# A change to a kernel

A Trainium2 kernel in raw Bass. Each change is traced through the code before it is run; then its result is given, and at the end why.

## The inputs

From the reference program:

~~~python
D_MODEL = 1024
BATCH = 1
SEQ = 512
DEPTH = 2
HEAD_DIM = 64
N_ATTN_HEADS = 8
ATTN_WIDTH = N_ATTN_HEADS * HEAD_DIM
DILATED_PATTERNS = ((128, 1), (512, 4), (2048, 16))
ROPE_THETA = 10000.0
NEG_INF = -1e30
N_DELTA_HEADS = 4
DELTA_DK = 128
DELTA_DV = 128
DELTA_K_WIDTH = N_DELTA_HEADS * DELTA_DK
DELTA_V_WIDTH = N_DELTA_HEADS * DELTA_DV
DELTA_CONV = 4
DELTA_CHUNK = 64
MIX_WIDTH = ATTN_WIDTH + DELTA_V_WIDTH
IN_COLS = 3 * ATTN_WIDTH + 2 * DELTA_K_WIDTH + 2 * DELTA_V_WIDTH + 2 * N_DELTA_HEADS
D_FF = 2816
FFN_CONV = 3
EPS = 1e-6
CHUNK = 64
POOL_WIDTH = D_MODEL // 2
POOL_WINDOWS = (2, 4, 8, 16)
N_POOL_GROUPS = len(POOL_WINDOWS)
POOL_GROUP = POOL_WIDTH // N_POOL_GROUPS
ATTN_WIDTH_2 = D_MODEL - POOL_WIDTH
N_HEADS = ATTN_WIDTH_2 // HEAD_DIM
ROPE_DIM = HEAD_DIM // 4
ROPE_THETA_2 = 500000.0
IDX_HEADS = 8
IDX_DIM = 64
IDX_ROPE_DIM = IDX_DIM // 4
TOPK_MAX = 256
Q_BLOCK = 64
D_FF_2 = 4 * D_MODEL
IN_WIDTH = sum(SPLITS)
def setup_inputs(seed=0):
    out = dict(first_inputs(seed))
    for name, value in second_inputs(seed + 1).items():
        if name != "x":
            out[name + "_2"] = value
    return out
def setup_inputs(seed=0):
    import zlib
    import numpy as np
    out = dict(_drawn_inputs(seed))
    spreads = {}
    factors = {'ffn_conv_b': 3.306,
     'g_pre_mix_2': 3.429,
     'pool_scale_2': 4.934,
     'g_post_mix_2': 4.716,
     'g_pre_ffn_2': 4.478,
     'g_post_ffn_2': 5.022}
    for name, (base, spread) in spreads.items():
        noise = np.random.default_rng([zlib.crc32(name.encode()), seed]).standard_normal(out[name].shape)
        drawn = base * np.exp(spread * noise) if base else spread * noise
        out[name] = __import__('jax').numpy.asarray(drawn.astype(out[name].dtype))
    for name, factor in factors.items():
        out[name] = (out[name] * factor).astype(out[name].dtype)
    return out
~~~

## The kernel

This version passes the check below. Parts that the changes do not touch are left out, as marked.

~~~python
from contextlib import ExitStack
import math
import numpy as np
import concourse.bass as bass
from concourse import mybir
F32 = mybir.dt.float32
F32R = mybir.dt.float32r
I32 = mybir.dt.int32
ALU = mybir.AluOpType
ACT = mybir.ActivationFunctionType
AX_X = mybir.AxisListType.X
P = 128
S = 512
D = 1024
KD = D // P
NT = S // P
LAYERS = 2
EPS = 1e-6
NEG = -1e30
REMOVED = -3e38
H1 = 8
HD = 64
HN = 4
CH = 64
NCH = S // CH
FF1 = 2816
NJ = FF1 // P
DCONV, FCONV = 4, 3
TOPK = 128
FF2 = 4096
NH2 = FF2 // P
HCH = 16
FCHUNKS = NH2 // HCH
U_IN = (28, 22)
POOL_U = 5
# ... lines 36 to 43 stand in the diff
SQ_NORM = ((0, 28), (0, 16))
SQ_OUT = ((20, 36), (8, 24))
ROOT, EXP, LOG, SILU = "sqrt_and_others", "exp_and_others", "natural_log", "silu_and_others"
SLOTS = 2 * 4 * NT + 3
# ... lines 48 to 59 left out
    second = []
# ... lines 61 to 66 left out
for _kind, _a, _k in ORDER:
# ... lines 68 to 76 left out
    return EVENT_OF["pre", t, k]
# ... lines 78 to 94 stand in the diff
         ("cos1", S), ("sin1", S), ("count", S), ("turn1", P), ("turn2", P),
         ("upto", P), ("even", 1), ("odd", 1), ("causal", P), ("level", 6 * P), ("icnt", 16)]
CAT, _o = {}, 0
for _n, _w in CONST:
# ... lines 99 to 106 left out
    at, o = {}, 0
    for n, w in table:
        at[n] = (o, w)
# ... lines 110 to 156 left out
        self.sem = ctx.enter_context(nc.semaphore(name))
        self.per, self.credit = per, credit
    def at(self, w, k):
        return self.credit + (LAYERS * self.per[0] if w.b else 0) + w.L * self.per[w.b] + k
class Where:
    def __init__(self, b, L):
        self.b, self.L = b, L
def build(nc, d):
    ctx = ExitStack()
    with ctx:
        def sb(name, shape, dt, c=ctx):
            return c.enter_context(nc.sbuf_tensor(name, shape, dt))
        def signal(name, first, second, credit=0):
            return Signal(ctx, nc, name, (first, second), credit)
# ... lines 171 to 176 left out
        hH = sb("hH", [P, KD, S], F32R)
        hL = sb("hL", [P, KD, S], F32R)
        raw = sb("raw", [P, 2, KD * P], F32)
        wH = sb("wH", [P, 2, KD * P], F32R)
        wL = sb("wL", [P, 2, KD * P], F32R)
        sq = sb("sq", [P, 2, S], F32)
        piece = sb("piece", [P, 2, S], F32)
# ... lines 184 to 214 left out
        with ExitStack() as share:
            mT2 = sb("mT2", [P, KD, S], F32, share)
            hidH2 = sb("hidH2", [P, HCH, S], F32R, share)
            hidL2 = sb("hidL2", [P, HCH, S], F32R, share)
# ... lines 219 to 231 stand in the diff
            pdL = sb("pdL", [P, 4, S], F32R, share)
# ... lines 233 to 235 left out
            pt2 = sb("pt2", [P, 2, S], F32, share)
# ... lines 237 to 242 stand in the diff
        DB = bank[0:3]
# ... lines 244 to 249 stand in the diff
        def prm(w, name, a, b):
            o = (PA2 if w.b else PA1)[name][0]
            return par[:, o + a:o + b]
        def prmd(w, name, i):
            return par[:, bass.ds(i + (PA2 if w.b else PA1)[name][0], 1)]
        loaded = [signal(f"loaded{s}", 16 * U1 // 2, 16 * U2 // 2) for s in range(2)]
        w_hi = signal("w_hi", U1, U2, 2)
        w_lo = signal("w_lo", U1, U2, 2)
        unit_done = signal("unit_done", U1, U2, 2)
        acc_free = [signal(f"acc_free{b}", GROUPS[0] // 2, (GROUPS[1] + 1 - b) // 2, 1) for b in range(2)]
        piece_ready = signal("piece_ready", *PIECES)
        piece_hi = signal("piece_hi", *PIECES)
        piece_lo = signal("piece_lo", *PIECES, 2)
# ... lines 263 to 283 left out
        turned = signal("turned", 12, 17)
# ... lines 285 to 291 stand in the diff
        pv_done = signal("pv_done", 32, 32)
        oa_read = signal("oa_read", 32, 32)
        tro_done = signal("tro_done", 16, 16)
# ... lines 295 to 317 left out
        glu_in = signal("glu_in", 2 * NJ, 0)
# ... lines 319 to 326 stand in the diff
        const_rest = ctx.enter_context(nc.semaphore("const_rest"))
# ... lines 328 to 332 left out
        def heads(ap):
# ... lines 334 to 344 left out
        def tile4(a, t):
# ... lines 346 to 352 stand in the diff
            o = P * (i * (i + 1) // 2)
            return bias2[:, o:o + P * (i + 1)]
        def att_step(n):
            return n // 2 % 4, n // 8, n % 2
        def att_place(w, i, dst):
            f0 = ATT[w.b][7]
            return dst[:, f0:f0 + 4, i * P:i * P + P]
# ... lines 360 to 373 left out
        DSTAT = bank[3:7]
# ... lines 375 to 385 left out
        def turn_of(b, u):
            if b == 0:
# ... lines 388 to 394 stand in the diff
        block = ctx.enter_context(nc.Block())
        @block.sync
        def _(sp):
            sp.dma_start(const[:, 0:CONST_FIRST], d["const"][:, 0:CONST_FIRST]).then_inc(const_in, 16)
# ... lines 399 to 405 stand in the diff
                sp.dma_start(x[:, 2 * q:2 * q + 2, :], d["x"][:, 2 * q:2 * q + 2, :]).then_inc(x_in[q], 16)
            sp.dma_start(const[:, CONST_FIRST:CONST_W], d["const"][:, CONST_FIRST:CONST_W]).then_inc(const_rest, 16)
# ... lines 408 to 419 stand in the diff
            sp.dma_start(d["out"], x[:, :, :]).then_inc(stored, 16)
            sp.wait_ge(stored, 16)
            for s in range(2):
                sp.wait_ge(loaded[s].sem, loaded[s].at(Where(1, LAYERS), 16))
            sp.wait_ge(par_loaded.sem, par_loaded.at(Where(1, LAYERS), 16))
        @block.gpsimd
        def _(pool):
            for ring in (w_lo, piece_lo):
                pool.nop().then_inc(ring.sem, ring.credit)
            def w_low(w, i2, s):
                pool.wait_ge(w_hi.sem, w_hi.at(w, 2 * i2 + s + 1))
                pool.wait_ge(unit_done.sem, unit_done.at(w, 2 * i2 + s - 1))
                pool.tensor_tensor(wL[:, s, :], raw[:, s, :], wH[:, s, :].bitcast(F32),
# ... lines 433 to 438 stand in the diff
            def layer_params(w):
                pool.wait_ge(par_in.sem, par_in.at(w, 1))
                pool.wait_ge(h_low.sem, h_low.at(w, KD))
                pool.dma_start(par_next[:, :], d["par"][w.L + (w.b * LAYERS + 1)]).then_inc(par_loaded.sem, 16)
# ... lines 443 to 455 left out
            for L in range(LAYERS):
# ... lines 457 to 486 left out
                with pool.Fori(0, 12) as i:
                    for s in range(2):
                        next_low(w, 40 + i, s)
            for L in range(LAYERS):
# ... lines 491 to 515 stand in the diff
                            next_low(w, 15 + 16 * c + i, s)
                            piece_low(w, N_HID2 + HCH * c + i * 2 + s, s, hidL2[:, bass.ds(i * 2 + s, 1), :],
                                      hidH2[:, bass.ds(i * 2 + s, 1), :])
# ... lines 519 to 522 left out
        def _(act):
            for ring in (w_hi, unit_done, *acc_free, sq_used, sc_read, turn_done, ix_used):
                act.nop().then_inc(ring.sem, ring.credit)
            def w_high(w, i2, s):
# ... lines 527 to 532 stand in the diff
                act.preload_act_table_set(name)
            def unit_wait(w, i2, s):
                act.wait_ge(unit_done.sem, unit_done.at(w, 2 * i2 + s + 1))
            def piece_high(w, n, s, dst, shape=lambda ap: ap):
                act.wait_ge(piece_ready.sem, piece_ready.at(w, n + 1))
                act.activation(dst, shape(piece[:, s, :]), ACT.Copy).then_inc(piece_hi.sem, 1)
            def square(w, r, s, src):
                act.wait_ge(sq_used.sem, sq_used.at(w, r - 1))
                act.activation(sq[:, s, :], src, ACT.Square).then_inc(sq_ready.sem, 1)
# ... lines 542 to 566 left out
            def turn_input(w, j, i2, s, bank_i, a2, scale):
                unit_wait(w, i2, s)
                act.wait_ge(turn_done.sem, turn_done.at(w, j - 1))
                act.activation(turn_src(w.b, j), ACC[bank_i][:, :], ACT.Copy,
                               scale=scale).then_inc(acc_free[bank_i].sem, 1)
# ... lines 572 to 581 stand in the diff
                    act.wait_ge(pt_done.sem, pt_done.at(w, m + 1))
                    if m >= 2:
# ... lines 584 to 592 stand in the diff
                act.activation(MT[w.b][:, k, :], ACC[bank_i][:, :], ACT.Copy)
                act.drain().then_inc(acc_free[bank_i].sem, 1)
# ... lines 595 to 613 left out
            for L in range(LAYERS):
# ... lines 615 to 729 left out
                next_high(w, 51, 1)
# ... lines 731 to 760 stand in the diff
                for c in range(FCHUNKS):
# ... lines 762 to 768 stand in the diff
                                           ACT.Square).then_inc(piece_hi.sem, 1)
                            next_high(w, i + 15 + 16 * c, s)
                    for k in range(KD):
                        bk = (49 + k) % 2
                        next_high(w, k + 23 + 16 * c, 0)
                        unit_wait(w, k + 23 + 16 * c, 1)
# ... lines 775 to 781 stand in the diff
                output_root(w, 1)
                next_high(w, 46, 1)
        @block.vector
        def _(dve):
            def new_piece(w, n):
                dve.wait_ge(piece_lo.sem, piece_lo.at(w, n - 1))
            def low(w, half, k):
# ... lines 789 to 815 left out
            def sum_output(w, half, of_bank=None):
                r0 = SQ_OUT[w.b][half]
                for k in range(KD):
                    if of_bank:
                        of_bank(k)
                    if 1 <= k < KD - 1:
                        dve.wait_ge(sq_ready.sem, sq_ready.at(w, r0 + k + 1))
                        first = sq[:, 0, :] if k == 1 else SQ_SUM[w.b][:, :]
                        dve.tensor_tensor(SQ_SUM[w.b][:, :], first, sq[:, k % 2, :],
                                          ALU.add).then_inc(sq_used.sem, 2 if k == 1 else 1)
                        dve.drain()
                dve.drain().then_inc(sq_summed.sem, 1)
# ... lines 828 to 861 left out
            def attention(w, n):
                q, k, v, sc, pt, ao, st, _, n0 = ATT[w.b]
                if n < 32:
                    wd = P * (att_step(n)[1] + 1)
                    c = n % 4
                    dve.wait_ge(sc_done.sem, sc_done.at(w, n + 1))
                    if n >= 2:
# ... lines 869 to 889 stand in the diff
                    new_piece(w, n0 + f)
                    dve.tensor_copy(piece[:, f % 2, :], TRO[:, :]).then_inc(piece_ready.sem, 1)
            def convolve(w, c):
                u = c + 12
                dve.wait_ge(conv_in.sem, conv_in.at(w, c + 1))
                for lag in (1, 2, 3):
                    last = dve.scalar_tensor_tensor(xconv(c)[:, lag:S], ACC[u % 2][:, 0:S - lag],
# ... lines 897 to 937 left out
            def delta_pre(w, t, k):
                e = ev_pre(t, k)
                psum, free = heads(DB[e % 3][:, :]), d_free[e % 3].sem
                E, A, X, XT = (r[t % 2][:, :, :] for r in (eb, ab, xb, xtb))
# ... lines 942 to 1024 left out
            for L in range(LAYERS):
# ... lines 1026 to 1073 left out
                with dve.Fori(0, NJ // 2) as i:
                    for q in range(2):
                        for s in range(2):
# ... lines 1077 to 1081 left out
                            for lag in (1, 2):
                                last = dve.scalar_tensor_tensor(
# ... lines 1084 to 1092 left out
                        dve.tensor_tensor(piece[:, q, :], mT1[:, 2 * q, :], mT1[:, 2 * q + 1, :],
                                          ALU.mult).then_inc(piece_ready.sem, 1)
                sum_output(w, 1)
# ... lines 1096 to 1102 stand in the diff
                else:
                    dve.scalar_tensor_tensor(score, r, iw[:, i, h:h + 1], score, ALU.mult,
                                             ALU.add).then_inc(ix_used.sem, 1)
# ... lines 1106 to 1112 left out
            def top_round(rounds):
# ... lines 1114 to 1119 left out
                for i in [i for i, r in rounds if r == TOPK // 8 - 1]:
                    score = bias_of(1, i)
# ... lines 1122 to 1125 left out
            def gate_scale(w):
                dve.wait_ge(gates_done.sem, gates_done.at(w, 1))
# ... lines 1128 to 1133 stand in the diff
                unit_scaled(w, POOL_U + g, u, acc_free[(POOL_U + g) % 2].sem)
                dve.drain()
                src = u
                for step in range(g + 1):
                    lag, dst = 1 << step, sc2[:, step % 2, :]
# ... lines 1139 to 1141 left out
                    src = dst
# ... lines 1143 to 1148 left out
                dve.drain().then_inc(piece_ready.sem, 1)
            for L in range(LAYERS):
# ... lines 1151 to 1157 stand in the diff
                        gate_scale(w)
                    for y in IX_AT.get(u + 1, ()):
                        index_score(w, y)
# ... lines 1161 to 1182 stand in the diff
                    with dve.Fori(0, HCH // 2) as i:
                        for s in range(2):
                            bk = (33 + s) % 2
                            dve.wait_ge(unit_done.sem, unit_done.at(w, i * 2 + 30 + 32 * c + s + 1))
# ... lines 1187 to 1189 left out
                def add_chunk(k):
                    bk = (49 + k) % 2
# ... lines 1192 to 1196 left out
        def _(pe):
            pe.wait_ge(const_in, 16)
            ident = cst("ident")
            def unit(w, i2, s, bk, a2, tiles, rhs_hi, rhs_lo, first=True, last=True, pieces=None, w0=0, done=True,
                     between=(), whole=(0, 0)):
                pe.wait_ge(w_lo.sem, w_lo.at(w, 2 * i2 + s + 1))
                if first:
                    pe.wait_ge(acc_free[bk].sem, acc_free[bk].at(w, a2))
                for k in range(tiles):
                    if pieces is not None:
                        n = whole[1] if whole[0] <= k < whole[1] else k + 1
                        pe.wait_ge(piece_lo.sem, piece_lo.at(w, pieces + n))
                    c = (w0 + k) * P
                    for j, (wt, rhs) in enumerate(((wH, rhs_hi(k)), (wL, rhs_hi(k)), (wH, rhs_lo(k)))):
                        mm = pe.matmul(ACC[bk][:, :], wt[:, s, c:c + P], rhs, start=first and k == 0 and j == 0,
                                       stop=last and k == tiles - 1 and j == 2)
                    for n, small in enumerate(between):
                        if k == n + tiles - 1 - len(between):
                            small()
                if done is None:
                    return mm
                mm.then_inc(unit_done.sem, 1)
# ... lines 1219 to 1236 left out
            def first_pair(w, i2, banks, a2, half):
                r0 = SQ_NORM[w.b][half]
                for s in range(2):
                    pe.wait_ge(w_lo.sem, w_lo.at(w, 2 * i2 + s + 1))
                    pe.wait_ge(acc_free[banks[s]].sem, acc_free[banks[s]].at(w, a2[s]))
                for k in range(KD):
                    c = k * P
                    pe.wait_ge(h_high.sem, h_high.at(w, KD * half + k + 1))
                    for s in range(2):
                        for j, wt in enumerate((wH, wL)):
                            pe.matmul(ACC[banks[s]][:, :], wt[:, s, c:c + P], hH[:, k, :], start=k == 0 and j == 0,
                                      stop=False)
                    pe.wait_ge(sq_ready.sem, sq_ready.at(w, r0 + k + 1))
                    add_token_sums(STAT, sq[:, k % 2, :], k == 0, k == KD - 1).then_inc(sq_used.sem, 1)
                for s in range(2):
                    for k in range(KD):
                        if s == 0:
                            if k == KD // 2:
                                norm_scale(w, half)
                            pe.wait_ge(h_low.sem, h_low.at(w, KD * half + k + 1))
                        mm = pe.matmul(ACC[banks[s]][:, :], wH[:, s, k * P:k * P + P], hL[:, k, :], start=False,
                                       stop=k == KD - 1)
                    mm.then_inc(unit_done.sem, 1)
# ... lines 1260 to 1278 left out
            def index_logits(w, y):
# ... lines 1280 to 1284 left out
                p0 = h % 2 * HD
                pe.matmul((PT, OA)[y % 2][:, 0:P * (i + 1)], iqT[p0:p0 + HD, h // 2, i * P:i * P + P],
# ... lines 1287 to 1294 stand in the diff
                else:
                    for t in range(NT):
                        tr = pe.transpose(SC[j % 2][:, t * P:t * P + P], src[:, t * P:t * P + P], ident)
                    tr.then_inc(turned.sem, 1)
            def narrow(w):
                pe.wait_ge(gw_lo.sem, gw_lo.at(w, 1))
                for k in range(KD):
                    for j, (a, g) in enumerate(((hH, gwH), (hH, gwL), (hL, gwH))):
                        mm = pe.matmul(TRO[0:8, :], g[:, k * 8:k * 8 + 8], a[:, k, :],
                                       start=k == 0 and j == 0, stop=k == KD - 1 and j == 2)
                mm.then_inc(gates_raw.sem, 1)
            def narrow_turn(w):
                for t in range(NT):
                    tr = pe.transpose(OA[:, t * 8:t * 8 + 8], gates_place(w.b)[:, t * P:t * P + P], ident[0:8, 0:8])
                tr.then_inc(gates_done.sem, 1)
# ... lines 1310 to 1316 stand in the diff
                    if n_ == 0:
                        pe.wait_ge(turn_done.sem, turn_done.at(w, (12, 17)[w.b]))
                    if 1:
# ... lines 1320 to 1325 stand in the diff
                    pe.wait_ge(prob.sem, prob.at(w, m + 1))
                    if m:
                        pe.wait_ge(pt_copied.sem, pt_copied.at(w, m))
# ... lines 1329 to 1334 stand in the diff
                    pe.wait_ge(pt_copied.sem, pt_copied.at(w, m + 1))
                    if m:
                        pe.wait_ge(oa_read.sem, oa_read.at(w, m))
                    for j in range(i + 1):
                        mm = pe.matmul(OA[:, 0:HD], pt[:, m % 2, j * P:j * P + P],
# ... lines 1340 to 1368 left out
            def delta_pre(w, t, k):
# ... lines 1370 to 1377 left out
                LT, A, X, XT, M = (r[t % 2] for r in (eb, ab, xb, xtb, mb))
# ... lines 1379 to 1440 left out
            with pe.Fori(0, LAYERS) as L:
# ... lines 1442 to 1489 left out
                with pe.Fori(0, KD // 2) as i:
                    for m in range(2):
                        for u in range(3):
                            y = 3 * m + u
                            unit(w, i * 3 + 40 + y // 2, y % 2, m, i + 40, min(8, NJ - 8 * u),
                                 lambda k, u=u: hidH1[:, 8 * u + k, :], lambda k, u=u: hidL1[:, 8 * u + k, :],
                                 first=u == 0, last=u == 2, pieces=N_HID1 + 8 * u if m == 0 else None)
                output_sum(w, 1)
# ... lines 1498 to 1507 stand in the diff
                        turn(w, turn_of(1, u - 1))
                    if u == 0:
# ... lines 1510 to 1540 stand in the diff
                output_sum(w, 1)
# ... lines 1542 to 1555 left out
    w0, w1, par0, par1 = [], [], [], []
# ... lines 1557 to 1602 left out
~~~

## The check

Each version is built for the chip and then run in the instruction-level simulator with its race detector on. The run must end, and the outputs must be finite and agree with the reference within bounds. A version can fail by a data race, a semaphore race, a deadlock, NaN or inf, wrong values, a read of memory that it has not written, or a refusal by the build. The simulator fills memory that was never written with NaN and refuses most reads of bytes that still belong to an earlier tile.

## Change 1, to the kernel above

~~~diff
--- before.py
+++ after.py
@@ -36,8 +36,13 @@
 U1 = 28 + 8 + 2 * NJ + 3 * KD
 U2 = 22 + 8 + NH2 + 2 * KD * FCHUNKS
 UNITS = (U1, U2)
-G_IN = (28, 25)
-GROUPS = (28 + 8 + 2 * NJ + KD, 25 + 8 + NH2 + KD * FCHUNKS)
+GROUPS = (28 + 8 + 2 * NJ + KD, 21 + 16 + NH2 + KD * FCHUNKS)
+WPOOL, IN2, HALF_A, HALF_B, FF_2 = 11, 22, 22, 26, 30
+G_HALF, G_FF2 = 21, 37
+def tensor_of(p):
+    return p if p < WPOOL else IN2 - 1 if p == WPOOL else p - 1
+def group_of(b, u):
+    return u - (b == 1 and u > WPOOL)
 N_ATT1, N_DN1, N_HID1 = 0, 4, 8
 N_PD2, N_PY2, N_ATT2, N_HID2 = 0, 4, 8, 12
 PIECES = (8 + NJ, 12 + NH2)
@@ -78,17 +83,27 @@
 def ev_scan(c, j):
     return EVENT_OF["scan", c, j]
 IX_AT, _y = {}, 0
-for _u, _n in ((6, 3), (7, 6), (8, 6), (9, 6), (10, 6), (11, 5)):
+for _u, _n in ((6, 3), (7, 6), (8, 6), (9, 6), (10, 6), (12, 5)):
     IX_AT[_u] = tuple(range(_y, _y + _n))
     _y += _n
 assert _y == 32
-TOP_AT, _r = {}, 0
-for _u, _n in ((9, 1), (10, 1), (11, 1), (12, 1), (13, 1), (14, 2), (15, 2), (16, 2), (17, 2), (18, 2), (19, 1)):
-    TOP_AT[_u] = [[(1, r), (2, r)] for r in range(_r, _r + _n)]
+TOP_AT, TOP_STEPS, _r, _r3 = {}, {}, 0, 0
+for _u in range(10, IN2):
+    _n, _n3 = 1 + (_u >= 18), int(_u >= 12)
+    TOP_AT[_u] = [[(1, r), (2, r)] + [(3, q) for q in range(_r3, _r3 + _n3)][r - _r:r - _r + 1]
+                  for r in range(_r, _r + _n)]
     _r += _n
+    _r3 += _n3
 assert _r == TOPK // 8
-TOP_AT[20] = [[(3, 0)]]
-TOP_STEPS = {(r - 1) * 22 // 15 + 1: [(3, r)] for r in range(1, TOPK // 8)}
+for _i, _q in enumerate(range(_r3, TOPK // 8)):
+    TOP_STEPS[2 * _i + 1] = [(3, _q)]
+FILL, _f = [], 0
+for _n in range(SLOTS):
+    _k = min(4 * KD - _f, (2, 1)[_n % 2] if _n < 16 else (1, 0)[_n % 2])
+    FILL.append(tuple(range(_f, _f + _k)))
+    _f += _k
+assert _f == 4 * KD
+HALVES_AT = {n: [i // 4 for i in steps if i % 4 == 3] for n, steps in enumerate(FILL)}
 TWO_PI = (6.28125, 0.0019350051879882812, 2 * math.pi - 6.28125 - 0.0019350051879882812)
 PI_BELOW = 3.1415925
 CONST = [("ident", P), ("ones", P), ("invf", 1), ("eps", 1), ("one", 1), ("qscale", 1), ("halfpi", 1),
@@ -219,13 +234,14 @@
             relu = sb("relu", [P, 2, S], F32, share)
             sq_sum2 = sb("sq_sum2", [P, S], F32, share)
         with ExitStack() as share:
+            sb("hold_mT2", [P, KD, S], F32, share)
             qT2 = sb("qT2", [P, 4, S], F32, share)
             kT2 = sb("kT2", [P, 4, S], F32, share)
             v2 = sb("v2", [P, NT, S], F32, share)
             iqT = sb("iqT", [P, 4, S], F32, share)
             ikT = sb("ikT", [P, S], F32, share)
             bias2 = sb("bias2", [P, 10 * P], F32, share)
-            ir = sb("ir", [P, 2, S], F32, share)
+            ir = sb("ir", [P, 4, S], F32, share)
             pu = sb("pu", [P, 2, S], F32, share)
             turn2 = sb("turn2_in", [P, 2, S], F32, share)
             pdH = sb("pdH", [P, 4, S], F32R, share)
@@ -237,6 +253,8 @@
             ao2 = sb("ao2", [P, 2, P], F32, share)
             st2 = sb("st2", [P, 17], F32, share)
             rope_r2 = sb("rope_r2", [P, 2, S], F32, share)
+            pwH = sb("pwH", [P, S], F32R, share)
+            pwL = sb("pwL", [P, S], F32R, share)
         bank = [ctx.enter_context(nc.psum_tensor(f"bank{i}", [P, S], F32)) for i in range(8)]
         ACC = bank[0:2]
         STAT = bank[2]
@@ -244,6 +262,7 @@
         SC = bank[3:5]
         PT, OA, TRO = bank[5:8]
         OSUM, R1, WARM = bank[5], bank[6], bank[4]
+        MIX = (bank[2], bank[7])
         def cst(name, a=0, b=None):
             o, n = CAT[name]
             return const[:, o + a:o + (n if b is None else b)]
@@ -285,7 +304,7 @@
         turn_done = signal("turn_done", 12, 17, 2)
         sc_done = signal("sc_done", 32, 32)
         sc_read = signal("sc_read", 32, 32, 2)
-        nmax = signal("nmax", 32, 32)
+        nmin = signal("nmin", 32, 32)
         prob = signal("prob", 32, 32)
         pt_done = signal("pt_done", 32, 32)
         pt_copied = signal("pt_copied", 32, 32)
@@ -319,8 +338,10 @@
         gelu_done = signal("gelu_done", NJ, 0)
         ix_done = signal("ix_done", 0, 32)
         ix_relu = signal("ix_relu", 0, 32)
-        ix_used = signal("ix_used", 0, 32, 2)
-        pool_done = signal("pool_done", 0, 4)
+        ix_used = signal("ix_used", 0, 32, 4)
+        half_done = signal("half_done", 0, 8)
+        rsum = signal("rsum", 32, 32)
+        pool_done = signal("pool_done", 0, 3)
         cos_done = signal("cos_done", 0, 13)
         rope_scaled = signal("rope_scaled", 0, 1)
         const_in = ctx.enter_context(nc.semaphore("const_in"))
@@ -346,7 +367,7 @@
             return gv[:, a + 4 * t:a + 4 * t + 4]
         ao1 = rstd[:, 0:2 * P].rearrange("p (m c) -> p m c", c=P)
         ATT = ((qT1, kT1, v1, sc1, pt1, ao1, st1, 0, N_ATT1), (qT2, kT2, v2, sc2, pt2, ao2, st2, 4, N_ATT2))
-        MX, NMX, SUM, RS = 0, 4, 8, 12
+        MN, SUM, RS = 0, 4, 8
         def bias_of(b, i):
             if b == 0:
                 return cst("count", S - P * (i + 1), S)
@@ -388,7 +409,15 @@
                 return u if u < 12 else None
             if u < POOL_U:
                 return u
-            return u - 4 if POOL_U + 4 <= u < 21 else None
+            return None if u < POOL_U + 4 or u == WPOOL else u - 4 - (u > WPOOL)
+        def unit_of_turn(b, j):
+            return j if b == 0 or j < POOL_U else j + 4 + (j + 4 >= WPOOL)
+        def acc_of(w, u):
+            g = group_of(w.b, u)
+            return g % 2, g // 2
+        def half_at(h, second):
+            g = G_HALF + KD * second + h
+            return g % 2, g // 2
         N_ROT = (8, 13)
         MT = (mT1, mT2)
         SQ_SUM = (rstd, sq_sum2)
@@ -399,7 +428,8 @@
             def load(w, src, i2, s):
                 sp.wait_ge(w_hi.sem, w_hi.at(w, 2 * i2 + s - 1))
                 sp.wait_ge(w_lo.sem, w_lo.at(w, 2 * i2 + s - 1))
-                sp.dma_start(raw[:, s, :], src).then_inc(loaded[s].sem, 16)
+                dst = raw[:, s, :] if len(src.shape) == 2 else raw[:, s, :].rearrange("p (u c) -> p u c", u=2)
+                sp.dma_start(dst, src).then_inc(loaded[s].sem, 16)
             for s in range(2):
                 load(Where(0, 0), d["w0"][s], 0, s)
             for q in range(4):
@@ -408,12 +438,23 @@
             with sp.Fori(1, U1 // 2) as i:
                 for s in range(2):
                     load(Where(0, 0), d["w0"][i * 2 + s], i, s)
-            for b in range(2):
-                with sp.Fori(1 - b, LAYERS) as L:
-                    w = Where(b, L)
-                    with sp.Fori(0, UNITS[b] // 2) as i:
-                        for s in range(2):
-                            load(w, d[f"w{b}"][L * UNITS[b] + i * 2 + s], i, s)
+            with sp.Fori(1, LAYERS) as L:
+                with sp.Fori(0, U1 // 2) as i:
+                    for s in range(2):
+                        load(Where(0, L), d["w0"][L * U1 + i * 2 + s], i, s)
+            with sp.Fori(0, LAYERS) as L:
+                w = Where(1, L)
+                for p in range(FF_2):
+                    if p < IN2:
+                        src = d["w1"][L * U2 + tensor_of(p)]
+                    else:
+                        second, j = divmod(p - HALF_A, 4)
+                        src = d["w1"][bass.ds(L * U2 + IN2 + 2 * j, 2), :, 512 * second:512 * second + 512]
+                        src = src.rearrange("u p c -> p u c")
+                    load(w, src, p // 2, p % 2)
+                with sp.Fori(FF_2 // 2, U2 // 2) as i:
+                    for s in range(2):
+                        load(w, d["w1"][L * U2 + i * 2 + s], i, s)
             for s in range(2):
                 load(Where(1, LAYERS), d["w1"][s], 0, s)
             sp.wait_ge(x_ready.sem, x_ready.at(Where(1, LAYERS), 0))
@@ -433,6 +474,13 @@
                                    ALU.subtract).then_inc(w_lo.sem, 1)
             def next_low(w, i2, s):
                 w_low(w, i2 + 1, s)
+            def low_of(w, p):
+                if w.b and p == WPOOL:
+                    pool.wait_ge(w_hi.sem, w_hi.at(w, p + 1))
+                    pool.tensor_tensor(pwL[:, :], raw[:, p % 2, 0:S], pwH[:, :].bitcast(F32),
+                                       ALU.subtract).then_inc(w_lo.sem, 1)
+                else:
+                    w_low(w, p // 2, p % 2)
             def piece_low(w, n, s, dst, hi, shape=lambda ap: ap):
                 pool.wait_ge(piece_hi.sem, piece_hi.at(w, n + 1))
                 pool.tensor_tensor(dst, shape(piece[:, s, :]), hi.bitcast(F32), ALU.subtract).then_inc(piece_lo.sem, 1)
@@ -491,25 +539,30 @@
                 w = Where(1, L)
                 layer_params(w)
                 pool.wait_ge(rope_scaled.sem, rope_scaled.at(w, 1))
-                for u in range(21):
-                    next_low(w, u // 2, u % 2)
+                for u in range(IN2):
+                    low_of(w, u + 2)
                     j = turn_of(1, u)
                     if j is not None and j < N_ROT[1]:
-                        pool.wait_ge(acc_free[u % 2].sem, acc_free[u % 2].at(w, u // 2 + 1))
+                        bk, a = acc_of(w, u)
+                        pool.wait_ge(acc_free[bk].sem, acc_free[bk].at(w, a + 1))
                         pool.wait_ge(turn_done.sem, turn_done.at(w, j - 1))
                         pool.tensor_tensor(pt2[:, j % 2, :], turn_src(1, j), rope_r(1)[0],
                                            ALU.mult).then_inc(cos_done.sem, 1)
                     if 0 < u - POOL_U <= 4:
                         g = u - POOL_U - 1
                         piece_low(w, N_PD2 + g, g % 2, pdL[:, g, :], pdH[:, g, :])
-                for g in range(4):
-                    piece_low(w, N_PY2 + g, g % 2, hL[:, g, :], hH[:, g, :])
-                next_low(w, 10, 1)
-                for f in range(4):
-                    piece_low(w, N_ATT2 + f, f % 2, att_place(w, f, hL), att_place(w, f, hH), heads)
-                with pool.Fori(0, 4) as i:
-                    for s in range(2):
-                        next_low(w, 11 + i, s)
+                    if u in (WPOOL + 1, WPOOL + 2):
+                        for g in (0, 1) if u == WPOOL + 1 else (2, 3):
+                            piece_low(w, N_PY2 + g, g % 2, hL[:, g, :], hH[:, g, :])
+                for n in range(SLOTS):
+                    for h in HALVES_AT[n]:
+                        if h % 2:
+                            low_of(w, HALF_A + h // 2 + 2)
+                    if n % 8 == 2 and n >= 10:
+                        f = (n - 10) // 8
+                        piece_low(w, N_ATT2 + f, f % 2, att_place(w, f, hL), att_place(w, f, hH), heads)
+                for p in range(HALF_B, FF_2):
+                    low_of(w, p + 2)
                 for c in range(FCHUNKS):
                     with pool.Fori(0, HCH // 2) as i:
                         for s in range(2):
@@ -527,6 +580,12 @@
                 act.wait_ge(loaded[s].sem, loaded[s].at(w, 16 * (i2 + 1)))
                 act.wait_ge(unit_done.sem, unit_done.at(w, 2 * i2 + s - 1))
                 act.activation(wH[:, s, :], raw[:, s, :], ACT.Copy).then_inc(w_hi.sem, 1)
+            def high_of(w, p):
+                if w.b and p == WPOOL:
+                    act.wait_ge(loaded[p % 2].sem, loaded[p % 2].at(w, 16 * (p // 2 + 1)))
+                    act.activation(pwH[:, :], raw[:, p % 2, 0:S], ACT.Copy).then_inc(w_hi.sem, 1)
+                else:
+                    w_high(w, p // 2, p % 2)
             def next_high(w, i2, s):
                 w_high(w, i2 + 1, s)
             def use_table(name):
@@ -572,10 +631,10 @@
             def attention(w, n):
                 q, k, v, sc, pt, ao, st, _, _ = ATT[w.b]
                 if n < 32:
-                    act.wait_ge(nmax.sem, nmax.at(w, n + 1))
+                    act.wait_ge(nmin.sem, nmin.at(w, n + 1))
                     wd = P * (att_step(n)[1] + 1)
                     act.activation(sc[:, n % 2, 0:wd], sc[:, n % 2, 0:wd], ACT.Exp,
-                                   bias=st[:, NMX + n % 4:NMX + n % 4 + 1],
+                                   bias=st[:, MN + n % 4:MN + n % 4 + 1], scale=-1.0,
                                    accum_out=st[:, SUM + n % 4:SUM + n % 4 + 1]).then_inc(prob.sem, 1)
                 m = n - 1
                 if 0 <= m < 32:
@@ -584,9 +643,27 @@
                         act.wait_ge(pv_done.sem, pv_done.at(w, m - 1))
                     wd = P * (att_step(m)[1] + 1)
                     act.activation(pt[:, m % 2, 0:wd], PT[:, 0:wd], ACT.Copy).then_inc(pt_copied.sem, 1)
+                m = n - 2
+                if 0 <= m < 32:
+                    c, p = m % 4, m // 2
+                    act.wait_ge(pv_done.sem, pv_done.at(w, m + 1))
+                    act.wait_ge(rsum.sem, rsum.at(w, m + 1))
+                    if p >= 2:
+                        act.wait_ge(tro_done.sem, tro_done.at(w, p - 1))
+                    act.activation(ao[:, p % 2, m % 2 * HD:m % 2 * HD + HD], OA[:, 0:HD], ACT.Copy,
+                                   scale=st[:, RS + c:RS + c + 1]).then_inc(oa_read.sem, 1)
                 if n % 8 == 2 and n >= 10:
                     f = (n - 10) // 8
                     piece_high(w, ATT[w.b][8] + f, f % 2, att_place(w, f, hH), heads)
+            def first_half(w, h):
+                p, (bk, a) = HALF_A + h // 2, half_at(h, 0)
+                if h % 2:
+                    act.wait_ge(unit_done.sem, unit_done.at(w, p + 1))
+                else:
+                    act.wait_ge(half_done.sem, half_done.at(w, h // 2 + 1))
+                act.activation(mT2[:, h, :], ACC[bk][:, :], ACT.Copy).then_inc(acc_free[bk].sem, 1)
+                if h % 2:
+                    high_of(w, p + 2)
             def out_unit(w, k, s, j2, half, bank_i):
                 unit_wait(w, j2, s)
                 square(w, SQ_OUT[w.b][half] + k, k % 2, ACC[bank_i][:, :])
@@ -731,30 +808,34 @@
             for L in range(LAYERS):
                 w = Where(1, L)
                 norm(w, 0)
-                for u in range(21):
+                for u in range(IN2):
                     for y in IX_AT.get(u, ()):
                         wd = P * (y // 8 + 1)
                         act.wait_ge(ix_done.sem, ix_done.at(w, y + 1))
-                        act.wait_ge(ix_used.sem, ix_used.at(w, y - 1))
-                        act.activation(ir[:, y % 2, 0:wd], (PT, OA)[y % 2][:, 0:wd], ACT.Relu,
+                        act.wait_ge(ix_used.sem, ix_used.at(w, y - 3))
+                        act.activation(ir[:, y % 4, 0:wd], (PT, OA)[y % 2][:, 0:wd], ACT.Relu,
                                        scale=HD ** -0.5).then_inc(ix_relu.sem, 1)
                     j = turn_of(1, u)
                     if j is not None:
-                        turn_input(w, j, u // 2, u % 2, u % 2, u // 2, HD ** -0.5 if 5 <= j < 9 else 1.0)
-                    next_high(w, u // 2, u % 2)
+                        turn_input(w, j, u // 2, u % 2, *acc_of(w, u), HD ** -0.5 if 5 <= j < 9 else 1.0)
+                    high_of(w, u + 2)
                     if 0 < u - POOL_U <= 4:
                         g = u - POOL_U - 1
                         piece_high(w, N_PD2 + g, g % 2, pdH[:, g, :])
-                for g in range(4):
-                    piece_high(w, N_PY2 + g, g % 2, hH[:, g, :])
-                next_high(w, 10, 1)
+                    if u in (WPOOL + 1, WPOOL + 2):
+                        for g in (0, 1) if u == WPOOL + 1 else (2, 3):
+                            piece_high(w, N_PY2 + g, g % 2, hH[:, g, :])
                 for n in range(SLOTS):
+                    for h in HALVES_AT[n - 1] if n else ():
+                        first_half(w, h)
                     attention(w, n)
                 use_table(ROOT)
-                for k in range(KD):
-                    out_unit(w, k, k % 2, 11 + k // 2, 0, (25 + k) % 2)
-                    if k < KD - 1:
-                        next_high(w, 11 + k // 2, k % 2)
+                for h in range(KD):
+                    bk, a = half_at(h, 1)
+                    act.wait_ge(acc_free[bk].sem, acc_free[bk].at(w, a + 1))
+                    square(w, SQ_OUT[1][0] + h, h % 2, mT2[:, h, :])
+                    if h % 2 and h < KD - 1:
+                        high_of(w, HALF_B + h // 2 + 2)
                 output_root(w, 0)
                 next_high(w, 14, 1)
                 norm(w, 1)
@@ -762,7 +843,7 @@
                     with act.Fori(0, HCH // 2) as i:
                         for s in range(2):
                             bk, n = (33 + s) % 2, N_HID2 + HCH * c + s
-                            act.wait_ge(acc_free[bk].sem, acc_free[bk].at(w, i + 12 * c + 16 + s + 1))
+                            act.wait_ge(acc_free[bk].sem, acc_free[bk].at(w, i + 12 * c + 18 + s + 1))
                             act.wait_ge(piece_lo.sem, piece_lo.at(w, i * 2 + n - 1))
                             act.activation(piece[:, s, :], relu[:, s, :], ACT.Square).then_inc(piece_ready.sem, 1)
                             act.activation(hidH2[:, bass.ds(i * 2 + s, 1), :], relu[:, s, :],
@@ -775,7 +856,7 @@
                         if c == 0:
                             act.activation(mT2[:, k, :], ACC[bk][:, :], ACT.Copy).then_inc(acc_free[bk].sem, 1)
                         else:
-                            act.wait_ge(acc_free[bk].sem, acc_free[bk].at(w, k // 2 + 12 * c + 24 + k % 2 + 1))
+                            act.wait_ge(acc_free[bk].sem, acc_free[bk].at(w, k // 2 + 12 * c + 26 + k % 2 + 1))
                             square(w, SQ_OUT[1][1] + k, k % 2, mT2[:, k, :])
                         if c == 0 or k < KD - 1:
                             next_high(w, k + 23 + 16 * c, 1)
@@ -869,21 +950,14 @@
                         dve.wait_ge(pt_done.sem, pt_done.at(w, n - 1))
                     dve.memset(st[:, 16:17], 0.0)
                     dve.tensor_tensor_reduce(sc[:, n % 2, 0:wd], SC[n % 2][:, 0:wd], bias_of(w.b, att_step(n)[1]),
-                                             1.0, NEG, ALU.add, ALU.max,
-                                             st[:, MX + c:MX + c + 1]).then_inc(sc_read.sem, 1)
-                    dve.drain()
-                    dve.tensor_scalar(st[:, NMX + c:NMX + c + 1], st[:, MX + c:MX + c + 1], -1.0, None,
-                                      ALU.mult).then_inc(nmax.sem, 1)
-                m = n - 2
+                                             -1.0, -REMOVED, ALU.add, ALU.min,
+                                             st[:, MN + c:MN + c + 1]).then_inc(sc_read.sem, 1)
+                    dve.drain().then_inc(nmin.sem, 1)
+                m = n - 1
                 if 0 <= m < 32:
-                    c, p = m % 4, m // 2
-                    dve.wait_ge(pv_done.sem, pv_done.at(w, m + 1))
-                    dve.reciprocal(st[:, RS + c:RS + c + 1], st[:, SUM + c:SUM + c + 1])
-                    dve.drain()
-                    if p >= 2:
-                        dve.wait_ge(tro_done.sem, tro_done.at(w, p - 1))
-                    dve.tensor_scalar(ao[:, p % 2, m % 2 * HD:m % 2 * HD + HD], OA[:, 0:HD],
-                                      st[:, RS + c:RS + c + 1], None, ALU.mult).then_inc(oa_read.sem, 1)
+                    c = m % 4
+                    dve.wait_ge(prob.sem, prob.at(w, m + 1))
+                    dve.reciprocal(st[:, RS + c:RS + c + 1], st[:, SUM + c:SUM + c + 1]).then_inc(rsum.sem, 1)
                 if n % 8 == 2 and n >= 10:
                     f = (n - 10) // 8
                     dve.wait_ge(tro_done.sem, tro_done.at(w, 4 * f + 4))
@@ -1096,7 +1170,7 @@
                 residual(w, 1, "postff", layer_after(w))
             def index_score(w, y):
                 i, h = y // 8, y % 8
-                score, r = bias_of(1, i), ir[:, y % 2, 0:P * (i + 1)]
+                score, r = bias_of(1, i), ir[:, y % 4, 0:P * (i + 1)]
                 dve.wait_ge(ix_relu.sem, ix_relu.at(w, y + 1))
                 if h == 0:
                     dve.tensor_scalar(score, r, iw[:, i, 0:1], None, ALU.mult).then_inc(ix_used.sem, 1)
@@ -1128,6 +1202,21 @@
                 dve.tensor_scalar(iw[:, :, :], OA[:, 0:32].rearrange("p (t h) -> p t h", h=8),
                                   8 ** -0.5, None, ALU.mult)
                 dve.drain()
+            def pool_scaled(w, g):
+                if g == 1:
+                    dve.wait_ge(unit_done.sem, unit_done.at(w, WPOOL + 1))
+                else:
+                    dve.wait_ge(pool_done.sem, pool_done.at(w, (1, 0, 2, 3)[g]))
+                new_piece(w, N_PY2 + g)
+                dve.tensor_scalar(piece[:, g % 2, :], MIX[g % 2][:, :], prm(w, "pscale", g, g + 1), None,
+                                  ALU.mult).then_inc(piece_ready.sem, 1)
+            def add_half(w, h):
+                p, (bk, a) = HALF_B + h // 2, half_at(h, 1)
+                if h % 2:
+                    dve.wait_ge(unit_done.sem, unit_done.at(w, p + 1))
+                else:
+                    dve.wait_ge(half_done.sem, half_done.at(w, 4 + h // 2 + 1))
+                dve.tensor_tensor(mT2[:, h, :], mT2[:, h, :], ACC[bk][:, :], ALU.add).then_inc(acc_free[bk].sem, 1)
             def pool_window(w, g):
                 win = 2 << g
                 u = pu[:, g % 2, :]
@@ -1151,7 +1240,7 @@
                 w = Where(1, L)
                 dve.wait_ge(rope_ready, 1)
                 norm_scales(w)
-                for u in range(21):
+                for u in range(IN2):
                     if u == 0:
                         copy_gates(w)
                     if u == 2:
@@ -1161,22 +1250,18 @@
                     j = turn_of(1, u)
                     if j is not None:
                         turn_finish(w, j)
-                    else:
+                    elif u != WPOOL:
                         pool_window(w, u - POOL_U)
+                    if u in (WPOOL, WPOOL + 1):
+                        for g in (0, 1) if u == WPOOL else (2, 3):
+                            pool_scaled(w, g)
                     for rounds in TOP_AT.get(u, ()):
                         top_round(rounds)
-                for g in range(4):
-                    a = 21 + g
-                    dve.wait_ge(pool_done.sem, pool_done.at(w, g + 1))
-                    new_piece(w, N_PY2 + g)
-                    dve.tensor_scalar(piece[:, g % 2, :], ACC[a % 2][:, :], prm(w, "pscale", g, g + 1), None,
-                                      ALU.mult).then_inc(acc_free[a % 2].sem, 1)
-                    dve.drain().then_inc(piece_ready.sem, 1)
                 for n in range(SLOTS):
                     attention(w, n)
                     if n in TOP_STEPS:
                         top_round(TOP_STEPS[n])
-                sum_output(w, 0)
+                sum_output(w, 0, lambda h: add_half(w, h))
                 residual(w, 0, "post", (w, 1))
                 dve.wait_ge(rstd_ready.sem, rstd_ready.at(w, 2))
                 for c in range(FCHUNKS):
@@ -1287,8 +1372,8 @@
                           ikT[p0:p0 + HD, 0:P * (i + 1)], start=True, stop=True).then_inc(ix_done.sem, 1)
             def turn(w, j):
                 src = turn_src(w.b, j)
-                u = j if w.b == 0 or j < POOL_U else j + 4
-                pe.wait_ge(acc_free[u % 2].sem, acc_free[u % 2].at(w, u // 2 + 1))
+                bk, a = acc_of(w, unit_of_turn(w.b, j))
+                pe.wait_ge(acc_free[bk].sem, acc_free[bk].at(w, a + 1))
                 if j < N_ROT[w.b]:
                     pe.matmul(SC[j % 2][:, :], cst("turn2" if w.b else "turn1"), src, start=True,
                               stop=True).then_inc(turned.sem, 1)
@@ -1310,7 +1395,32 @@
             def keep_warm(free, n):
                 for _ in range(n):
                     pe.matmul(free[:, 0:P], cst("ones"), ident, start=True, stop=True)
-            def attention(w, n):
+            def pool_mix(w, g):
+                if g == 0:
+                    pe.wait_ge(w_lo.sem, w_lo.at(w, WPOOL + 1))
+                pe.wait_ge(piece_lo.sem, piece_lo.at(w, N_PD2 + g + 1))
+                if g >= 2:
+                    pe.wait_ge(piece_ready.sem, piece_ready.at(w, N_PY2 + g - 1))
+                c = g * P
+                pe.matmul(MIX[g % 2][:, :], pwH[:, c:c + P], pdH[:, g, :], start=True, stop=False)
+                pe.matmul(MIX[g % 2][:, :], pwL[:, c:c + P], pdH[:, g, :], start=False, stop=False)
+                pe.matmul(MIX[g % 2][:, :], pwH[:, c:c + P], pdL[:, g, :], start=False,
+                          stop=True).then_inc(unit_done.sem if g == 1 else pool_done.sem, 1)
+            def half_step(w, h, k, second):
+                p, (bk, a) = (HALF_B if second else HALF_A) + h // 2, half_at(h, second)
+                if k == 0:
+                    if h % 2 == 0:
+                        pe.wait_ge(w_lo.sem, w_lo.at(w, p + 1))
+                    pe.wait_ge(acc_free[bk].sem, acc_free[bk].at(w, a))
+                    if h == 0:
+                        pe.wait_ge(piece_lo.sem, piece_lo.at(w, (N_ATT2 if second else N_PY2) + 4))
+                c, kk = h % 2 * 512 + k * P, k + 4 * second
+                pe.matmul(ACC[bk][:, :], wH[:, p % 2, c:c + P], hH[:, kk, :], start=k == 0, stop=False)
+                pe.matmul(ACC[bk][:, :], wL[:, p % 2, c:c + P], hH[:, kk, :], start=False, stop=False)
+                mm = pe.matmul(ACC[bk][:, :], wH[:, p % 2, c:c + P], hL[:, kk, :], start=False, stop=k == 3)
+                if k == 3:
+                    mm.then_inc(unit_done.sem if h % 2 else half_done.sem, 1)
+            def attention(w, n, fill=()):
                 q, k, v, sc, pt, ao, st, _, n0 = ATT[w.b]
                 for n_ in (n,) if n < 32 else ():
                     f, i, h = att_step(n_)
@@ -1320,6 +1430,8 @@
                         pe.wait_ge(sc_read.sem, sc_read.at(w, n - 1))
                     pe.matmul(SC[n_ % 2][:, 0:P * (i + 1)], q[h * HD:h * HD + HD, f, i * P:i * P + P],
                               k[h * HD:h * HD + HD, f, 0:P * (i + 1)], start=True, stop=True).then_inc(sc_done.sem, 1)
+                for i in fill[0:1]:
+                    half_step(w, i // 4, i % 4, 0)
                 m = n - 1
                 if 0 <= m < 32:
                     f, i, h = att_step(m)
@@ -1329,6 +1441,8 @@
                     for j in range(i + 1):
                         tr = pe.transpose(PT[:, j * P:j * P + P], sc[:, m % 2, j * P:j * P + P], ident)
                     tr.then_inc(pt_done.sem, 1)
+                for i in fill[1:2]:
+                    half_step(w, i // 4, i % 4, 0)
                 m = n - 2
                 if 0 <= m < 32:
                     f, i, h = att_step(m)
@@ -1498,10 +1612,16 @@
             with pe.Fori(0, LAYERS) as L:
                 w = Where(1, L)
                 first_pair(w, 0, (0, 1), (0, 0), 0)
-                for u in range(21):
-                    if u > 1:
-                        unit(w, u // 2, u % 2, u % 2, u // 2, KD, h_hi, h_lo,
+                for u in range(IN2):
+                    if u == WPOOL:
+                        for g in (0, 1):
+                            pool_mix(w, g)
+                    elif u > 1:
+                        unit(w, u // 2, u % 2, *acc_of(w, u), KD, h_hi, h_lo,
                              between=[lambda y=y: index_logits(w, y) for y in IX_AT.get(u, ())])
+                    if u == WPOOL + 1:
+                        for g in (2, 3):
+                            pool_mix(w, g)
                     if u == 2:
                         pe.wait_ge(gates_copied.sem, gates_copied.at(w, 1))
                     if u and turn_of(1, u - 1) is not None:
@@ -1510,31 +1630,24 @@
                         narrow(w)
                     if u == 2:
                         narrow_turn(w)
-                turn(w, turn_of(1, 20))
-                for g in range(4):
-                    a = 21 + g
-                    mm = unit(w, 10, 1, a % 2, a // 2, 1, lambda k, g=g: pdH[:, g, :], lambda k, g=g: pdL[:, g, :],
-                              pieces=N_PD2 + g, w0=g, done=None)
-                    mm.then_inc(pool_done.sem, 1)
-                pe.wait_ge(pool_done.sem, pool_done.at(w, 4))
-                pe.nop().then_inc(unit_done.sem, 1)
+                turn(w, turn_of(1, IN2 - 1))
                 for n in range(SLOTS):
-                    attention(w, n)
-                    keep_warm(STAT, 3)
-                with pe.Fori(0, KD // 2) as i:
-                    for s in range(2):
-                        unit(w, i + 11, s, (25 + s) % 2, i + 12 + s, KD, h_hi, h_lo, pieces=(N_PY2, None)[s],
-                             whole=(4, 8))
+                    attention(w, n, FILL[n])
+                    if n < 16:
+                        keep_warm(STAT, 1)
+                for h in range(KD):
+                    for k in range(4):
+                        half_step(w, h, k, 1)
                 output_sum(w, 0)
-                first_pair(w, 15, (1, 0), (16, 17), 1)
+                first_pair(w, 15, (1, 0), (18, 19), 1)
                 for c in range(FCHUNKS):
                     with pe.Fori(1 - c, HCH // 2) as i:
                         for s in range(2):
-                            unit(w, i + 15 + 16 * c, s, (33 + s) % 2, i + 12 * c + 16 + s, KD, h_hi, h_lo)
+                            unit(w, i + 15 + 16 * c, s, (33 + s) % 2, i + 12 * c + 18 + s, KD, h_hi, h_lo)
                     with pe.Fori(0, KD // 2) as i:
                         for m in range(2):
                             for s in range(2):
-                                unit(w, i * 2 + 23 + 16 * c + m, s, (49 + m) % 2, i + 12 * c + 24 + m, KD,
+                                unit(w, i * 2 + 23 + 16 * c + m, s, (49 + m) % 2, i + 12 * c + 26 + m, KD,
                                      lambda k, s=s: hidH2[:, 8 * s + k, :], lambda k, s=s: hidL2[:, 8 * s + k, :],
                                      first=s == 0, last=s == 1,
                                      pieces=N_HID2 + HCH * c + 8 * s if m == 0 else None)
~~~

### Trace

1. The diff in order.
- Constants: GROUPS[1] = 21+16+32+16 = 85; WPOOL = 11, IN2 = 22, halves at 22 and 26, FF at 30.
- IX_AT, TOP_AT, TOP_STEPS, FILL and HALVES_AT: schedules only.
- SBUF: `hold_mT2`, `ir` of 4 slots, `pwH`, `pwL`. PSUM: `MIX` = banks 2 and 7.
- Signals: nmin, ix_used credit 4, half_done 8, rsum, pool_done 3. Helpers: turn_of, unit_of_turn, acc_of, half_at.
- SP: loads of positions 0..29 unrolled, with two-tensor halves.
- Pool and ACT: low_of and high_of; pool-output pieces (PY2) moved to u = 12 and 13 of the input loop; halves placed inside attention.
- ACT and DVE attention: negated scores, min, reciprocal at n-1, output scaling on ACT.
- DVE: pool_scaled at u = 11 and 12, add_half.
- PE: pool_mix, half_step, new group numbers (18, 26).

2. Counters. unit_done per layer: 22 positions (position 11 counted by `pool_mix` at g == 1), 4 + 4 half positions, then 64, so 94 = U2. The groups of bank 0 number (85+1)//2 = 43 and of bank 1 42. Half A at h=0 is g=21, bank 1, a=10; half B ends at g=36, bank 0, a=18. FF starts at g=37, bank 1, a=18, then bank 0, a=19, as in `first_pair(w, 15, (1, 0), (18, 19), 1)`. The counts close.

3. Loads. `tensor_of(11)` = 21, the pool tensor; `tensor_of(12)` = 11 and `tensor_of(21)` = 20. Half position 22 takes tensors 22 and 23, columns 0:512; `half_step` reads `h % 2 * 512 + k * P` with kk = k, and columns 512: with kk = k+4. These match. Each slot gets 47 loads a layer.

4. Top-k. Rounds at u = 10..17 are 8 and at 18..21 another 8, total 16 = TOPK // 8. For i = 3, ten rounds run in the loop and q = 10..15 at slots 1,3,..,11; i = 3 is first used by attention at n = 24. The DVE scores y = 21..26 at u = 9 and 27..31 at u = 11, before the rounds that need them. Scratch inside `top_round` is left out.

5. Could PE and DVE block each other around u = 11? `pool_mix(2)` waits for piece_ready at 5, which comes from `pool_scaled(w, 0)` on DVE at u = 11. DVE first does `index_score` for IX_AT[12], needing logits issued inside PE unit 12. PE issues unit 12 before `pool_mix(2)`. Then `pool_scaled(2)` needs piece_lo 5 and `pool_scaled(3)` needs 6, from the pieces split at u = 12 on ACT and Pool. DVE first runs turn_finish for j = 7, which needs PE unit 13 and then turn 7; unit 13 needs w_lo at 14, given by `low_of(w, 13)` at u = 11. No cycle is seen.

6. The PSUM banks of MIX. Bank 7 held the gate logits; PE waits for `gates_copied` at u = 2. Bank 2 holds token sums; `pool_mix(0)` waits for a PD2 piece, which DVE makes after `norm_scales`. `keep_warm(STAT, 1)` comes after attention slot 0, whose wait is turn_done 17; DVE passed pool_scaled(2) and (3) at u = 12, before its later turns. These close on the printed waits.

7. What do the moved PY2 pieces overwrite? ACT at u = 12: `piece_high(w, N_PY2 + g, g % 2, hH[:, g, :])` for g = 0, 1, and at u = 13 for g = 2, 3. Pool writes `hL[:, g, :]` at the same u. `hH` and `hL` hold the projections' input: `first_pair` reads `hH[:, k, :]` and `hL[:, k, :]` for units 0 and 1.

Units 2..21, apart from position 11, use `unit(..., KD, h_hi, h_lo, ...)`. The definition of `h_hi` is left out, yet the removed lines fix it. The old output projection passed the same `h_hi, h_lo` with `pieces=(N_PY2, None)[s]`, and the old code wrote those pieces into `hH[:, g, :]` and `hL[:, g, :]`. So h_hi(k) addresses hH[:, k, :]. The old code wrote them after the 21-unit loop, and its attention still came later; the new code writes them with units 13..21 still to run over k = 0..7.

8. Is any order imposed that makes unit 13 read first? ACT at u = 12 does `turn_input`, which waits for unit_done at 13 (units 0..12). `high_of(w, 14)` then waits for unit_done at p-1 = 13 again. `piece_high` for g = 0 waits only for piece_ready at 5, which is `pool_scaled(w, 0)` on DVE, following unit 10's turn, the index scores and pool_mix(0). None of these waits for unit 13.

On the other side, unit 13 waits for w_lo at 14 (Pool at u = 11), acc_free of group 10, and through pool_mix(3) for piece_ready at 6. It waits for no ACT write of `hH`. So PE reads hH[:, 0, :] in unit 13 while ACT may write it. The Trainium skill says the engines run their own instruction streams and synchronise only through semaphores, and that unsynced access to the same memory is a hazard. The pair is unordered on every schedule.

9. Later units. Unit 15 waits for w_lo at 16, which Pool gives at u = 13 after its piece_low calls for g = 0, 1 at u = 12, each of which waited for ACT's piece. Unit 15 therefore certainly reads pool outputs in tiles 0 and 1 in place of the projections' input. The remaining k and v projections would be wrong as well, even without the overlap.

10. Attention. The score is negated: min of -(s + bias), then `scale=-1.0` with bias = min gives exp(s - max), the same function. The reduce starts at `-REMOVED` = 3e38, a fitting seed for min. The reciprocal at n-1 waits for `prob`; ACT scales OA after pv_done and `rsum`, then increments oa_read. The tro_done guard moved with it.

11. Memory. mT2 is protected by `hold_mT2` during attention. `sq_sum2` at offset 84 KiB of its share now lies in pdL, whose PE reads precede the DVE writes through pool_done 3. The full total cannot be formed with the tensors left out.

12. Weighing. The certain fault is the PY2 write into hH and hL at u = 12 and 13, ahead of the last readers of the projections' input. It is met first as an unordered ACT write against PE reads in unit 13 (and Pool writes of hL likewise), which the race detector should report; wrong projections are the same fault's second face. Unseen space or scratch rank below it. The forecast is a data race.

Verdict before the run: it fails with a data race (chance of passing: 4 in 100).

### Result

The version failed with a data race.

~~~text
RaceCondition: Single-core race (core 0)
READ(hH) without proper synchronization with prior op WRITE(hH) which is Activation instruction #1042, but this READ is only synchronized with Activation instructions through #1039.
Prior Instruction I-3984 : ACT Activation wait:S[piece_ready]>=65 out=[dt.float32r@hH_set:[[4096, 128], [1, 512]]] in=[dt.float32@piece_set:[[1024, 128], [1, 512]], 0, 1, 0] func=ActivationFunctionType.Copy  update:S[piece_hi]++1
Current Instruction I-13155 :  PE Matmult wait:S[acc_free0]>=R[PE_tmp_13085] out=[dt.float32@bank0_set:[[512, 128], [1, 512]]] in=[dt.float32r@hH_set:[[4096, 128], [1, 512]], dt.float32r@wH_set+1024:[[2048, 128], [1, 128]]] start_tensor_calc=True stop_tensor_calc=False tile_size=(128, 128) tile_position=(0, 0) 
~~~

## Trying a fix

Steps 7 and 8 found this. ACT instruction #1042 waits for `piece_ready` 65 = 2*30 + N_PY2 + 1, so it writes `hH[:, 0, :]` for g = 0. The Matmult reads that tile with slot 1 and `acc_free0`, unit 13; `pdH` and `pdL` can hold the pool outputs.

~~~diff
--- before.py
+++ after.py
@@ -554,5 +554,5 @@
                     if u in (WPOOL + 1, WPOOL + 2):
                         for g in (0, 1) if u == WPOOL + 1 else (2, 3):
-                            piece_low(w, N_PY2 + g, g % 2, hL[:, g, :], hH[:, g, :])
+                            piece_low(w, N_PY2 + g, g % 2, pdL[:, g, :], pdH[:, g, :])
                 for n in range(SLOTS):
                     for h in HALVES_AT[n]:
@@ -825,5 +825,5 @@
                     if u in (WPOOL + 1, WPOOL + 2):
                         for g in (0, 1) if u == WPOOL + 1 else (2, 3):
-                            piece_high(w, N_PY2 + g, g % 2, hH[:, g, :])
+                            piece_high(w, N_PY2 + g, g % 2, pdH[:, g, :])
                 for n in range(SLOTS):
                     for h in HALVES_AT[n - 1] if n else ():
@@ -1416,7 +1416,8 @@
                         pe.wait_ge(piece_lo.sem, piece_lo.at(w, (N_ATT2 if second else N_PY2) + 4))
                 c, kk = h % 2 * 512 + k * P, k + 4 * second
-                pe.matmul(ACC[bk][:, :], wH[:, p % 2, c:c + P], hH[:, kk, :], start=k == 0, stop=False)
-                pe.matmul(ACC[bk][:, :], wL[:, p % 2, c:c + P], hH[:, kk, :], start=False, stop=False)
-                mm = pe.matmul(ACC[bk][:, :], wH[:, p % 2, c:c + P], hL[:, kk, :], start=False, stop=k == 3)
+                hi, lo = (hH, hL) if second else (pdH, pdL)
+                pe.matmul(ACC[bk][:, :], wH[:, p % 2, c:c + P], hi[:, kk, :], start=k == 0, stop=False)
+                pe.matmul(ACC[bk][:, :], wL[:, p % 2, c:c + P], hi[:, kk, :], start=False, stop=False)
+                mm = pe.matmul(ACC[bk][:, :], wH[:, p % 2, c:c + P], lo[:, kk, :], start=False, stop=k == 3)
                 if k == 3:
                     mm.then_inc(unit_done.sem if h % 2 else half_done.sem, 1)
~~~

Each tile g of `pdH` and `pdL` is rewritten only after `pool_mix(w, g)` has read it, through `pool_done` or `unit_done`, `piece_ready` and `piece_hi`. Half A reads it before `add_half` lets DVE write the overlapping `sq_sum2`. `hH` and `hL` stay intact through unit 21. No count or space total changes. The risk is a second fault in the rest of the change, such as top-k scratch in left-out lines. Chance of passing: 80 in 100.

The patched version passed the check.

The pass confirms that the reported race is gone and that no other fault stops the check; the patched version was not run on a chip. The patch cures the fault. It adds no wait and gives up no overlap: the pieces are still split at u = 12 and 13, and half A still fills attention. No run tested the three edits apart, so none is proven alone. The printed code shows no further place to mend.

## Why change 1 failed

A buffer may take new contents only after the last reader of the old ones, and engines are ordered only by semaphores. Before the change, ACT's `turn_input` at u = 20 waited for the last unit that reads the projections' input, and the pieces came after the loop.

A chip would be harmed: the Trainium skill's overview calls unsynchronised access to the same memory a real hazard, and unit 15 certainly reads overwritten tiles.

The trace in hindsight. The forecast of a data race was right. Steps 7 and 8 decided it and hold. Step 7 inferred the left-out `h_hi` from the old output projection; the reported read of `hH` confirms it. Step 9's wrong projections were not run to a value, but the printed waits make them certain. Step 11 left the space total open; this version built and ran, which settles it. Step 4 left the scratch of `top_round` unseen; the patched version has the same schedule and passed, which settles it for the simulator only.

To carry over. When a producer is moved earlier into a loop and keeps its destination buffer, list the old contents' remaining readers in that loop and find, for each, a wait, a drain or a chain of waits that puts the read before the new write. Where none exists, add one, keep the write later, or give the new contents another buffer that is free by then, as the patch does.
